# A change to a kernel

A Trainium2 kernel in raw Bass. Each change is traced through the code before it is run; then its result is given, and at the end why.

## The inputs

From the reference program:

~~~python
D_MODEL = 1024
BATCH = 1
SEQ = 1024
DEPTH = 1
D_MIX = D_MODEL
D_SGU = D_MIX // 2
SGU_GROUPS = 4
SGU_GROUP_DIM = D_SGU // SGU_GROUPS
CHUNK = 128
N_HEADS = 8
HEAD_DIM = (D_MIX - D_SGU) // N_HEADS
N_KV_HEADS = 2
GQA_GROUP = N_HEADS // N_KV_HEADS
ROT_DIM = HEAD_DIM // 4
ROPE_THETA = 500000.0
IDX_HEADS = 8
IDX_DIM = 64
TOPK_MAX = 256
Q_BLOCK = 128
D_FF = 4 * D_MODEL
EPS = 1e-6
COL_SIZES = (D_SGU, D_SGU,
             N_HEADS * HEAD_DIM,
             N_KV_HEADS * HEAD_DIM,
             N_KV_HEADS * HEAD_DIM,
             IDX_HEADS * IDX_DIM,
             IDX_DIM,
             IDX_HEADS)
D_IN = sum(COL_SIZES)
_first_inputs = first_inputs
_narrow_inputs = first_inputs
RWKV_WIDTH = D_MODEL // 2
RWKV_HEAD = 64
RWKV_HEADS = RWKV_WIDTH // RWKV_HEAD
DECAY_LORA = 64
AAA_LORA = 64
GATE_LORA = 128
LNX_EPS = 64e-5
DECAY_SCALE = math.exp(-0.5)
SSM_WIDTH = D_MODEL // 2
SSM_GROUP = 16
SSM_GROUPS = SSM_WIDTH // SSM_GROUP
SSM_STATE = 64
def setup_inputs(seed=0):
    out = dict(first_inputs(seed))
    for name, value in second_inputs(seed + 1).items():
        if name != "x":
            out[name + "_2"] = value
    return out
def setup_inputs(seed=0):
    import zlib
    import numpy as np
    out = dict(_drawn_inputs(seed))
    spreads = {}
    factors = {}
    for name, (base, spread) in spreads.items():
        noise = np.random.default_rng([zlib.crc32(name.encode()), seed]).standard_normal(out[name].shape)
        drawn = base * np.exp(spread * noise) if base else spread * noise
        out[name] = __import__('jax').numpy.asarray(drawn.astype(out[name].dtype))
    for name, factor in factors.items():
        out[name] = (out[name] * factor).astype(out[name].dtype)
    return out
~~~

## The kernel

This version passes the check below. Parts that the changes do not touch are left out, as marked.

~~~python
from contextlib import ExitStack, nullcontext
import numpy as np
import concourse.bass as bass
from concourse import mybir
P = 128
S = 1024
D = 1024
HALF = 512
KT = D // P
NT = S // P
D_SGU = 512
HEADS = 8
# ... lines 13 to 15 left out
FT = D_FF // P
# ... lines 17 to 19 left out
SHIFT_TILES = 14
# ... lines 21 to 37 left out
COLS = [
# ... lines 39 to 61 left out
        self.sem = nc.alloc_semaphore(name) if ctx is None else ctx.enter_context(nc.semaphore(name))
        self.n = 0
    def at(self, count):
        return self.n + count
class Share:
    def __init__(self, of, base, every=1):
        self.sem, self.of, self.base, self.every = of.sem, of, base, every
    def at(self, count):
        return self.of.n + self.base + self.every * count
# ... lines 71 to 75 left out
        self.psum = ctx.enter_context(nc.psum_tensor("psum", [P, 8, HALF], F32))
        self.ring = self.sbuf(ctx, "weight_ring", [P, RING, KT * P])
        self.cols = self.sbuf(ctx, "cols", [P, N_COLS])
# ... lines 79 to 82 left out
        self.slab_loaded = [self.flag(f"slab_loaded_{i}") for i in range(RING)]
        self.slab_used = self.flag("slab_used")
        self.slab_high = self.flag("slab_high")
        self.slab_split = self.flag("slab_split")
        self.tile_high = self.flag("tile_high")
        self.tile_split = self.flag("tile_split")
        self.part_free = self.flag("part_free")
        self.acc_free = self.flag("acc_free")
# ... lines 91 to 125 left out
    def stay_busy(self, pe, bank, times):
        for _ in range(times):
            pe.matmul(self.psum[:, bank, 0:P], self.const("ident"), self.const("ident"), start=True, stop=True)
# ... lines 129 to 133 left out
        at = COL_AT[name][0] + t
        return self.cols[:, at:at + n]
    def const(self, name):
        at, n = CONST_AT[name]
# ... lines 138 to 145 left out
    def wait(self, n=None):
        self.eng.wait_ge(self.of.sem, self.n if n is None else n)
# ... lines 148 to 151 left out
    sem, value = chain
# ... lines 153 to 164 left out
    weights, cols = after
# ... lines 166 to 169 left out
def rms_norm(nc, K, ctx, src, tiles, out, gain, bias=None, add=None, size=None, eps="eps",
             side=None, store=None):
# ... lines 172 to 280 left out
    psum = K.psum
# ... lines 282 to 297 left out
        _, after = K.turn_of_ring()
        by_pe = [s for s in range(FIRST_BY_PE, LATER) if (s - FIRST_BY_PE) % 2 == 0 or s > FIRST_BY_PE + 2 * (ALTERNATE - 1)]
        by_dve = [s for s in range(LATER) if s not in by_pe]
        at = {}
# ... lines 302 to 311 left out
                sp.dma_start(K.cols[:], K.dram["cols"]).then_inc(K.setup.sem, 16)
# ... lines 313 to 448 left out
        for f, many in ((landed[0], 16), (landed[1], 16), (K.load_done, 16), (K.slab_used, len(by_pe)), (K.sq_ready, KT),
                        (K.sq_used, KT), (K.pe_done, 4), (K.act_done, 4), (K.root_ready, 2), (row_kept, 2),
                        (w_val_landed, 16), (slab_added, len(by_dve))):
# ... lines 452 to 473 left out
def rotate_and_score(nc, K, x, parts, rot, cos, sin, packed, partner, score, val, w_idx, w_val, bits):
    N = 10
    weights = [K.dram["w_rot"][t] for t in ROT_ORDER]
    high, low = parts
    psum = K.psum
    used0, loaded0 = K.slab_used.n + RING, [f.n for f in K.slab_loaded]
    ahead, after = K.turn_of_ring()
# ... lines 481 to 485 left out
    with ExitStack() as ctx:
        w_high = K.sbuf(ctx, "weight_high", [P, 2, KT * P], F32R)
        w_low = K.sbuf(ctx, "weight_low", [P, 2, KT * P], F32R)
# ... lines 489 to 494 left out
        high0, split0, tile0, xhigh0, kept0 = K.slab_high.n, K.slab_split.n, K.tile_split.n, K.tile_high.n, K.acc_free.n + 2
# ... lines 496 to 502 left out
        def wait_used(eng, t):
            eng.wait_ge(K.slab_used.sem, used0 + t + 1)
# ... lines 505 to 514 left out
        with nc.Block(no_gpsimd_drain=True) as block:
# ... lines 516 to 656 left out
            def _(dve):
# ... lines 658 to 714 left out
                for t in range(N):
                    many = 2 * pairs_by_tile[t]
# ... lines 717 to 733 left out
    for f, many in ((mod_added, LATER), (unpacked, 32 * (N - len(LAST_ROTATED))), (values_made, NT),
                    (values_copied, NT)) + tuple((f, 16 * FIRST_BY_RING // 4) for f in landed):
# ... lines 736 to 742 left out
def select_and_gate(nc, K, parts, merged, score, bits, rot, found, cos, sin, packed):
    high, low = parts
# ... lines 745 to 752 left out
    ahead, after = K.turn_of_ring()
    assert ahead
    with ExitStack() as ctx:
# ... lines 756 to 760 left out
        w_high = K.sbuf(ctx, "weight_high", [P, 2, KT * P], F32R)
        w_low = K.sbuf(ctx, "weight_low", [P, 2, KT * P], F32R)
# ... lines 763 to 791 left out
        with nc.Block(no_gpsimd_drain=True) as block:
# ... lines 793 to 815 left out
            def _(pe):
                def tokens(n, k, first, last):
                    slot, cols, at = k // 2, slice(k % 2 * D_SGU, (k % 2 + 1) * D_SGU), slice(n * P, (n + 1) * P)
# ... lines 819 to 897 left out
            def _(act):
# ... lines 899 to 937 left out
                SQUARES = {4: 0, 6: 1, 7: 2, 8: 3, 12: 4, 16: 5, 17: 6, 18: 7}
# ... lines 939 to 1151 left out
def attend(nc, K, rot, val, never, found, out, gated):
# ... lines 1153 to 1159 left out
    banks = [(i, half) for i, (b, _) in enumerate(steps) for half in range(1 if b < 4 else 2)]
# ... lines 1161 to 1176 left out
        low = K.sbuf(ctx, "minus_max", [P, 2, HEADS])
# ... lines 1178 to 1189 left out
        psum = K.psum
# ... lines 1191 to 1468 left out
def mix_and_ffn(nc, K, x_twin, room_twin, hid_twin, weights, x_from, w_up, w_down, gain, bias, first, x_dram, kept, out=None, shared_block=None):
    OUTS, MIX, PAIRS, STEPS = 4, 2 * KT, FT // 2, 56
    SLOTS, REC = 6, 7 * HALF
    x_kept, p1_kept_dram, hid_dram, s2_dram = kept
    ahead, after = K.turn_of_ring()
    assert ahead
    halves = (slice(0, HALF), slice(HALF, S))
    (x, x_operand), (room, room_operand), (hid_b, hid_operand) = x_twin, room_twin, hid_twin
    psum = K.psum
    ones = K.const("ones")
# ... lines 1479 to 1483 left out
    if first:
        SQUARES = [("joined", KT), ("DVE", KT), ("DVE", OUTS), ("DVE", OUTS), ("DVE", OUTS), ("PE", KT), ("DVE", OUTS - 1),
                   ("PE", 1), ("PE", KT)]
        X2_0, X2_1, Y_0A, Y_1A, Y_1B, X3_1, Y_0E, Y_0L, X3_0 = range(9)
    else:
        SQUARES = [("DVE", OUTS), ("DVE", OUTS), ("DVE", OUTS), ("DVE", 2), ("PE", OUTS - 2)]
        Y_0A, Y_1A, Y_1B, Y_0E, Y_0L = range(5)
    begin, takers, counts = [], [], {"PE": 0, "DVE": 0}
    for who, many in SQUARES:
# ... lines 1493 to 1516 left out
    w_landed, tiles_by, w_adds_by = [], [], []
# ... lines 1518 to 1522 left out
    with ExitStack() as ctx:
# ... lines 1524 to 1527 left out
        pair_high, pair_low = pairs_operand[:, 0:KT * HALF], pairs_operand[:, KT * HALF:2 * KT * HALF]
        source = [(pair_high, pair_low), (late_operand[:, 0:KT * HALF], late_operand[:, KT * HALF:2 * KT * HALF])]
        flat_x, flat_r = (at[:].rearrange("p t s -> p (t s)") for at in (x, room))
        flat_x_operand, flat_r_operand = (at[:].rearrange("p t s -> p (t s)") for at in (x_operand, room_operand))
# ... lines 1532 to 1539 left out
        root_o_down, root_x_down, acc_early = parts[:, 0:2 * HALF], parts[:, 2 * HALF:4 * HALF], parts[:, 4 * HALF:5 * HALF]
# ... lines 1541 to 1560 left out
        (w_rounded, w_split, pair_rounded, pair_split) = K.slab_high, K.slab_split, K.tile_high, K.tile_split
        rounded0, split0, load0 = pair_rounded.n + MIX, pair_split.n + MIX, K.load_done.n
# ... lines 1563 to 1569 left out
        later_x_stored = K.shared_flag("ffn_later_x_stored")
# ... lines 1571 to 1574 left out
        SLABS, OPERANDS = MIX + PAIRS + 1, MIX + KT
# ... lines 1576 to 1581 left out
        tile_ended = Share(product, len(order))
# ... lines 1583 to 1593 left out
        def wait(eng, of, count):
            eng.wait_ge(of.sem, of.at(count))
# ... lines 1596 to 1603 left out
        loaded_next = [at + sum(16 if n < MIX else 32 for n in range(slot, SLABS, RING)) for slot, at in enumerate(loaded0)]
# ... lines 1605 to 1608 left out
        def wait_used(eng, n):
            if n < MIX:
                eng.wait_ge(K.slab_used.sem, used0 + n + 1)
            elif n == MIX:
                wait_product(eng, "p1", 0)
            else:
                wait_product(eng, "p2", n - MIX - 1)
        def wait_taken(eng, j):
            who, count = takers[j]
            wait(eng, {"PE": sq_summed, "DVE": acc_added}[who], count)
        def sq_at(j):
            if first and j < begin[Y_0A]:
                return tiles(flat_r, 8 + j % 2)
            if first and begin[X3_1] <= j < begin[Y_0E]:
                return tiles(pairs, 8 + j - begin[X3_1])
            return sq_down[j % 4]
# ... lines 1625 to 1634 left out
        def w_high(n):
            return parts_operand[:, (n % 2) * KT * P:(n % 2 + 1) * KT * P]
        def w_low(n):
# ... lines 1638 to 1641 left out
        def residual(h, t):
            return x[:, t, halves[h]]
        NORMED, AHEAD = OPERANDS + 5 + STEPS, SLABS + 2 * PAIRS + STEPS
        def next_high(h, t):
            return x_operand[:, t, halves[h]]
# ... lines 1647 to 1655 stand in the diff
                def load(n):
                    slot = n % RING
                    wait(sp, w_split, n - RING + 1)
                    if n < MIX:
                        sp.dma_start(K.ring[:, slot, :], weights[n % KT]).then_inc(K.slab_loaded[slot].sem, 16)
                        return
                    m = n - MIX
                    sp.dma_start(K.ring[:, slot, 0:HALF], w_up[max(m - 1, 0)][:, HALF:2 * HALF]) \
                        .then_inc(K.slab_loaded[slot].sem, 16)
                    sp.dma_start(K.ring[:, slot, HALF:2 * HALF], w_up[min(m, PAIRS - 1)][:, 0:HALF]) \
                        .then_inc(K.slab_loaded[slot].sem, 16)
                def keep_x(h):
# ... lines 1668 to 1671 left out
                    sp.dma_start(x_kept[:, :, halves[h]], x[:, :, halves[h]]).then_inc(x_stored.sem, 16)
# ... lines 1673 to 1783 left out
                for n in range(STEPS):
# ... lines 1785 to 1790 left out
                    if 50 <= n < 50 + RING and after is not None:
                        slab, cols = n - 50, after[1]
# ... lines 1793 to 1815 left out
            def _(pe):
# ... lines 1817 to 1873 left out
                def sum_squares(bank, group, begins=True, idle=0):
                    many = SQUARES[group][1]
                    for i in range(many):
                        j = begin[group] + i
                        K.stay_busy(pe, 4, idle)
                        wait(pe, sq_made, j + 1)
                        sum_of(bank, sq_at(j), begins=begins and i == 0, ends=i == many - 1).then_inc(sq_summed.sem, 1)
# ... lines 1881 to 1886 left out
                def early(what, m):
# ... lines 1888 to 1905 left out
                def down(what, n, u):
                    whi, wlo, hhi, hlo = sets[n % 2]
                    last = steps[n + 1][0] != what if n + 1 < STEPS else True
                    if what == "p65":
                        for slot, base, opens in ((1, 0, False), (0, OUTS, u == 0)):
                            for t in range(OUTS):
                                if slot == 0 and u == 0:
                                    wait(pe, c_added, t + 1)
                                pass_over(psum[:, base + t, :], (whi, wlo), slot * HALF + t * P, (hhi, hlo), slot, opens,
                                          u == PAIRS - 1, slot == 1).then_inc(tile_ended.sem, 1)
# ... lines 1916 to 1918 left out
                    for t in range(OUTS):
# ... lines 1920 to 1928 left out
                        mm.then_inc(tile_ended.sem, 1)
# ... lines 1930 to 1938 left out
                for m in range(PAIRS + 1):
                    wait(pe, w_split, MIX + m + 1)
# ... lines 1941 to 1990 left out
                sum_of(6, acc_early, ends=False)
# ... lines 1992 to 1998 stand in the diff
                def square(j, of):
                    if taken_first(j) is not None:
                        wait_taken(act, taken_first(j))
                    act.activation(sq_at(j), of, ACT.Square).then_inc(sq_made.sem, 1)
# ... lines 2003 to 2005 left out
                def log_of(to, bank):
                    logs.append(to)
                    act.activation(to, psum[:, bank, :], ACT.Ln, scale=1.0 / D, bias=K.col("eps")).then_inc(log_made.sem, 1)
                def root_of(to):
                    wait(act, log_made, len(logs))
                    act.activation(to, to, ACT.Exp, scale=-0.5).then_inc(root_made.sem, 1)
# ... lines 2012 to 2017 stand in the diff
                def round_source(half, k):
                    act.activation(tiles(source[half][0], k), room[:, k, halves[half]], ACT.Copy).then_inc(pair_rounded.sem, 1)
                def round_w(n):
                    act.wait_ge(K.slab_loaded[n % RING].sem, landed(n))
                    wait(act, w_split, 2)
                    wait_used(act, n - 2)
                    act.activation(w_high(n), K.ring[:, n % RING, :], ACT.Copy).then_inc(w_rounded.sem, 1)
# ... lines 2025 to 2036 left out
                def square_first_x(t):
                    act.wait_ge(added.sem, added0 + t + 1)
                    act.activation(tiles(o, t), residual(0, t), ACT.Square).then_inc(sq_made.sem, 1)
# ... lines 2040 to 2050 left out
                def shift_h(half, k):
                    if half == 0:
                        act.wait_ge(pair_split.sem, split0 + k + 1)
# ... lines 2054 to 2244 left out
                for n in range(STEPS):
# ... lines 2246 to 2258 left out
                    if 43 <= n < 47:
# ... lines 2260 to 2264 left out
                        square(begin[Y_1A] + t, tiles(y22, t) if first else residual(1, OUTS + t))
                    if n == 49:
                        for t in range(OUTS):
                            wait(act, c_added, 2 * OUTS + t + 1)
                            square(begin[Y_1B] + t, tiles(y12, t) if first else residual(1, t))
                    if n == 50:
                        load_log_table(3)
                    if n == 51:
                        wait(act, summed, 4 if first else 3)
                        root(((root_o_down if first else root_x_down)[:, halves[1]], 4))
# ... lines 2275 to 2280 stand in the diff
                        square(begin[Y_0E] + t, psum[:, t, :])
                        if t == 2:
                            load_log_table(0)
                    wait(act, sq_summed, 2)
                    root((root_o_down[:, halves[0]], 6))
                    for t in range(KT):
                        square_x(X3_0, 0, t, 3 * KT + t + 1)
# ... lines 2288 to 2299 stand in the diff
                    for t in range(KT):
                        round_normed(0, t, KT + t)
                else:
                    for t in range(OUTS):
                        wait(act, c_added, 3 * OUTS + t + 1)
                        square(begin[Y_0E] + t, residual(0, OUTS + t))
                        if t == 1:
                            load_log_table(2)
                    wait(act, sq_summed, counts["PE"])
                    root((root_x_down[:, halves[0]], 6))
# ... lines 2310 to 2339 left out
            def _(dve):
                def rest(high, low, of):
                    return dve.tensor_tensor(out=low, in0=of, in1=plain(high), op=ALU.subtract)
                def split_w(n):
# ... lines 2344 to 2346 left out
                    dve.tensor_copy(w_high(n), K.ring[:, n % RING, :]).then_inc(w_rounded.sem, 1)
                    rest_of_w(n)
                def rest_of_w(n):
                    wait(dve, w_rounded, n + 1)
                    rest(w_high(n), w_low(n), K.ring[:, n % RING, :]).then_inc(w_split.sem, 1)
                def wait_root(count):
                    wait(dve, root_made, count)
# ... lines 2354 to 2368 left out
                def add_square(group, i, to, opens):
                    j = begin[group] + i
                    wait(dve, sq_made, j + 1)
                    if opens:
                        dve.tensor_copy(to, sq_at(j)).then_inc(acc_added.sem, 1)
# ... lines 2374 to 2495 left out
                def rest_of_down(n):
                    whi, wlo, hhi, hlo = sets[n % 2]
# ... lines 2498 to 2514 left out
                def add_second(h, t, count):
                    add_scaled(h, t, output_of(h, t), 40, count, tmp_down, root_o_down, ALU.add if t < OUTS else ALU.subtract)
# ... lines 2517 to 2636 left out
                for n in range(STEPS):
                    if n == 16:
                        for t in range(OUTS):
                            wait(dve, tile_ended, tiles_by[14] + t + 1)
# ... lines 2641 to 2653 left out
                    if n == 49:
                        for t in range(OUTS):
                            wait(dve, tile_ended, tiles_by[47] + t + 1)
# ... lines 2657 to 2684 left out
                    if first and n >= 51:
                        for t in {51: (0,), 52: (1, 2), 53: (3, 4), 54: (5, 6), 55: (7,)}[n]:
                            add_second(1, t, 2 * KT + t)
# ... lines 2688 to 2692 left out
                    if n + 2 < STEPS:
                        add_down_weights(n + 2)
                if first:
                    def normed(half, t):
                        dve.scalar_tensor_tensor(out=hid_b[:, 2 * t + half, :], in0=residual(half, t), scalar=out(t),
                                                 in1=root_x_down[:, halves[half]], op0=ALU.mult, op1=ALU.mult) \
                            .then_inc(h_made.sem, 1)
# ... lines 2700 to 2728 stand in the diff
                        add_output(residual(0, OUTS + t), residual(0, OUTS + t), t, ALU.subtract)
                        if 1 <= t <= 2:
                            add_square(Y_0E, t - 1, acc_early, False)
                    wait(dve, dw_split, STEPS)
# ... lines 2733 to 2739 stand in the diff
                    (w_added_up, 3 * PAIRS + w_adds_by[-1]), (seeded, PAIRS), (c_made, 2 * PAIRS + (3 if first else 4) * OUTS), (t_hid, 3 * PAIRS),
                    (early_added, 0 if first else 3 * OUTS),
                    (sq_made, len(takers)), (acc_added, counts["DVE"]), (sq_summed, counts["PE"]), (tmp_made, made[0]),
                    (summed, 4 if first else 3), (root_made, 8 if first else 4), (log_made, 8 if first else 4),
                    (added, 4 * KT if first else MIX), (stored, 16 * KT if first else 0),
                    (later_x_stored, 16 if first else 0),
# ... lines 2746 to 2748 left out
        f.n += many
    for n in range(SLABS):
        K.slab_loaded[n % RING].n += 16 if n < MIX else 32
    for b, f in enumerate(p1_stored):
# ... lines 2753 to 2771 left out
def shift_and_features(nc, K, h, parts, parts_dram, decay_dram, gate_dram, mag, s5_dram, w_ahead, block):
    dram = K.dram
    high, low = parts
    gate, bonus = h[:, 0:WT, :], h[:, WT:2 * WT, :]
# ... lines 2776 to 2787 stand in the diff
    for j in range(WT):
        PE_EVENTS += [("rates", j, 0)] + ([("bonus", j - 1)] if j else []) + [("rates", j, 1), ("sums", j)]
# ... lines 2790 to 2803 left out
    with ExitStack() as ctx:
        def buf(name, shape):
            return K.sbuf(ctx, name, list(shape))
        w_high = K.sbuf(ctx, "weight_high", [P, 2, KT * P], F32R)
        w_low = K.sbuf(ctx, "weight_low", [P, 2, KT * P], F32R)
# ... lines 2809 to 2816 left out
        dt, are, small, em, theta, turns, cos, sin, half, t0, t1, nr, ar, ai, rden, cr, ci = (
            buf(n, (P, M)) for n in (
                "dt", "are", "dt_are", "expm1", "theta", "theta_turns", "cos_theta", "sin_theta", "sin_half", "s5_t0",
                "s5_t1", "nr", "abar_re", "abar_im", "rden", "coef_re", "coef_im"))
# ... lines 2821 to 2851 left out
        early = [K.shared_flag(f"landed_{g}") for g in range(2)]
# ... lines 2853 to 2865 left out
        def at(g):
            return slice(g * HALF, (g + 1) * HALF)
        def rkv(j, g):
            base = 1 + 3 * (j % 2)
            return [zm[:, base + i, at(g)] for i in range(3)]
# ... lines 2871 to 2877 stand in the diff
            eng.wait_ge(K.posted.sem, mixed0 + n + 1)
        def steps_of(n):
            j, i = (n - 4) // 3, (n - 4) % 3
            return (j, i) if n >= 4 and j < WT else (None, None)
        with nullcontext():
            @block.vector
            def _(dve):
                c = Chain(dve, K.dve_done)
                def done(event, ins):
                    assert c.step(ins) == dve_at[event]
# ... lines 2888 to 2894 stand in the diff
                    t, to = SHIFT_ORDER[n], zm[:, room_of(n), 1:S]
                    dve.wait_ge(K.acc_free.sem, free0 + n + 1)
                    dve.scalar_tensor_tensor(out=to, in0=banks(n).rearrange("p b f -> p (b f)")[:, 0:S - 1],
                                             scalar=K.col("mu", t), in1=to, op0=ALU.mult, op1=ALU.add) \
                        .then_inc(K.posted.sem, 1)
                def rates_and_run(j, g):
                    k = rkv(j, g)[1]
                    wait_mixed(dve, 3 + 3 * j)
                    if j:
                        dve.wait_ge(early[g].sem, early0[g] + EARLY * j)
# ... lines 2905 to 2912 left out
                    done(("before", j, g), dve.tensor_tensor(out=tmp[:, g, :], in0=run[:, g, :], in1=rate[:, g, :],
                                                             op=ALU.subtract))
# ... lines 2915 to 3024 left out
                def inputs_to_state(o):
                    if o == 0:
                        for g in range(2):
                            dve.wait_ge(early[g].sem, early0[g] + EARLY * WT)
# ... lines 3029 to 3081 left out
                        dve.tensor_tensor(out=first, in0=first, in1=skip_at[rows].rearrange("p (s q) c -> p s q c", q=2), op=ALU.add).then_inc(skip_added.sem, 1)
                done("one_less", dve.tensor_scalar(one_less[:], K.col("mu", 0, SHIFT_TILES), -1.0, 1.0, op0=ALU.mult,
# ... lines 3084 to 3090 stand in the diff
                        guard(j, 0)
                        guard(j, 1)
                    if n < SHIFT_TILES:
# ... lines 3094 to 3132 left out
            def _(sp):
                def load(n):
                    sp.wait_ge(K.slab_split.sem, split0 + n - RING + 1)
# ... lines 3136 to 3138 left out
                def load_next(slot):
                    sp.wait_ge(K.slab_split.sem, split0 + N - RING + slot + 1)
# ... lines 3141 to 3192 left out
                for n in range(N):
# ... lines 3194 to 3205 left out
                    if n >= SHIFT_TILES:
                        t = n - SHIFT_TILES
                        sp.wait_ge(K.acc_free.sem, free0 + n + 1)
# ... lines 3209 to 3229 left out
                for g in range(2):
                    sp.wait_ge(early[g].sem, early0[g] + EARLY * WT)
# ... lines 3232 to 3234 left out
            @block.tensor
            def _(pe):
# ... lines 3237 to 3253 stand in the diff
                    cols = slice(k * P, (k + 1) * P)
                    whi, wlo = w_ahead[n]
                    for m, (w, x) in enumerate(((whi, high), (whi, low), (wlo, high))):
                        mm = pe.matmul(banks(n)[:, g, :], w[:, cols], x[:, k, at(g)],
                                       start=(k == 0 and m == 0), stop=(k == KT - 1 and m == 2))
                    if g == 0 and k == KT - 1:
                        mm.then_inc(K.slab_used.sem, 1)
                def first_two():
# ... lines 3262 to 3267 stand in the diff
                            if k:
                                part_of_half(1, g, k - 1)
# ... lines 3270 to 3274 left out
                def rates(j, g):
                    cols = slice(j * P, (j + 1) * P)
                    if j or g:
                        pe.wait_ge(act_sem, act_at["a", j - (g == 0), 1 - g])
                    pe.matmul(psum[:, 4, :], up[0:64, 0, cols], zm[0:64, 0, at(g)], start=True, stop=True)
# ... lines 3280 to 3315 left out
                for n in range(N):
# ... lines 3317 to 3321 left out
                    if n == 25:
                        lags()
# ... lines 3324 to 3329 stand in the diff
                                gate_lora(j, g)
                    j, i = (n - 3) // 3, (n - 3) % 3
# ... lines 3332 to 3341 left out
            def _(act):
# ... lines 3343 to 3345 left out
                def keep(n):
                    wait_used(act, n)
                    if n < SHIFT_TILES:
                        t = SHIFT_ORDER[n]
                        if n >= 8:
                            j = (n - 2) // 3 - 2
                            for g in range(2):
                                act.wait_ge(early[g].sem, early0[g] + EARLY * (j + 1))
                            act.wait_ge(dve_sem, dve_at["bonus", j, 1, 1])
                        act.activation(zm[:, room_of(n), :], banks(n), ACT.Identity, scale=one_less[:, t:t + 1]) \
                            .then_inc(K.acc_free.sem, 1)
                    else:
                        t = n - SHIFT_TILES
                        if t < 2:
                            for g in range(2):
                                act.wait_ge(early[g].sem, early0[g] + EARLY * (WT - 1))
# ... lines 3362 to 3364 left out
                        act.activation(stage(t), banks(n), ACT.Sigmoid).then_inc(K.acc_free.sem, 1)
# ... lines 3366 to 3374 left out
                def square(j, g):
                    act.wait_ge(dve_sem, dve_at["kk", j, g])
                    if j:
                        act.wait_ge(dve_sem, dve_at["beta_end", j - 1, g])
                        act.wait_ge(early[g].sem, early0[g] + EARLY * j)
                    done(("square", j, g), act.activation(norm[:, g, :], kk[:, g, :], ACT.Square))
                def exps(j, g):
                    act.wait_ge(dve_sem, dve_at["before", j, g])
# ... lines 3383 to 3412 left out
                for n in range(N):
# ... lines 3414 to 3417 left out
                    if n == 22:
                        for g in range(2):
                            act.wait_ge(early[g].sem, early0[g] + EARLY * WT)
# ... lines 3421 to 3435 left out
                    if n >= 3 and j < WT:
# ... lines 3437 to 3441 left out
                            square(j, 1)
                            exps(j, 0)
# ... lines 3444 to 3450 stand in the diff
                    (early[0], EARLY * WT), (early[1], EARLY * WT), (late[0], LATE * WT), (late[1], LATE * WT),
                    (gates_stored[0], 8 * GATE_TILES), (gates_stored[1], 8 * GATE_TILES)):
        f.n += many
    for n in range(N):
        K.slab_loaded[n % RING].n += 16
def split_proj(dve, K, n, w_parts):
    dve.wait_ge(K.slab_loaded[n].sem, K.slab_loaded[n].n + 16)
    split(dve, (K.slab_high.sem, K.slab_high.n + n + 1), K.ring[:, n, 0:WT * P], w_parts[:, proj_slot(n, 0), :],
          w_parts[:, proj_slot(n, 1), :]).then_inc(K.slab_split.sem, 1)
def proj_slot(n, part):
    return 2 - 2 * (n % 2) + part
def rwkv_chunks(nc, K, parts_dram, con, decay, y, bonus, gate, room, more_room, u_tokens, u_dram, block, w_parts):
    H, LEVELS = HEADS, 4
    TURNS = 4
    with ExitStack() as ctx:
# ... lines 3466 to 3490 left out
        low = buf("a_low", (P, H, CH))
# ... lines 3492 to 3507 left out
        idle = buf("idle", (P, 3))
        log_of_eps = buf("log_of_eps", (P, 1))
        psum = K.psum
# ... lines 3511 to 3522 left out
        def bank_heads(bank, n=HD):
# ... lines 3524 to 3535 left out
        with nullcontext():
# ... lines 3537 to 3553 left out
            def _(pe):
# ... lines 3555 to 3560 left out
                def scores(n, jj):
                    x = parts[:, n % 2]
                    if jj == 0:
# ... lines 3564 to 3569 left out
                        banks = (6, 7)
                    else:
# ... lines 3572 to 3576 left out
                        banks = (4, 5)
                    for jp in range(2):
                        j = 2 * jj + jp
                        for c in range(2):
                            for odd in range(2):
                                cols = slice(jp * 256 + c * P, jp * 256 + (c + 1) * P)
# ... lines 3583 to 4106 left out
N_MASKS = (N_R - S) // P
def u2_tokens(nc, K, parts, room, con, decay, decay_dram, block):
    high, low = parts
    used0, loaded0 = K.slab_used.n, [f.n for f in K.slab_loaded]
    ahead, after = K.turn_of_ring()
    assert ahead and WT == RING
    with ExitStack() as ctx:
        K.sbuf(ctx, "gates_under_way", [P, 2 * S - 18 * CH])
        w_high = K.sbuf(ctx, "u_weight_high", [P, WT, KT * P], F32R)
        K.sbuf(ctx, "table_under_way", [P, 7, S])
        w_low = K.sbuf(ctx, "u_weight_low", [P, WT, KT * P], F32R)
# ... lines 4118 to 4122 left out
        high0, split0, ready0, copied0 = K.slab_high.n, K.slab_split.n, K.pe_done.n, K.act_done.n
        with nullcontext():
            @block.sync
            def _(sp):
# ... lines 4127 to 4130 left out
                for half, rows in enumerate((slice(0, HD), slice(HD, P))):
                    for at, to in ((0, 2 - 2 * half), (2, 2 * half), (4, 4)):
                        many = 2 if at < 4 else N_MASKS - 4
# ... lines 4134 to 4188 left out
def rwkv_output(nc, K, out, y, parts, w_parts, g_a, gate_dram, s5, s5_dram, u_dram, last_tile, block):
    N, B = KT, BLOCK
# ... lines 4191 to 4193 left out
    psum = K.psum
    used0, loaded0 = K.slab_used.n + RING, [f.n for f in K.slab_loaded]
    high0, split0, tile0, xhigh0 = K.slab_high.n, K.slab_split.n, K.tile_split.n, K.tile_high.n
    free0, gated0, load0, pool0 = K.acc_free.n + 2, K.posted.n + 2, K.load_done.n, K.pool_done.n
    ahead, after = K.turn_of_ring()
# ... lines 4199 to 4201 left out
    squared, normed, var_copied = (last_tile[n] for n in ("squared", "normed", "var_copied"))
    with nullcontext():
        landed = [K.shared_flag(f"landed_{n}") for n in range(4)]
        landed0 = [f.n for f in landed]
        def w_high(n):
            return w_parts[:, proj_slot(n, 0), :]
        def w_low(n):
# ... lines 4209 to 4220 left out
        def banks(n):
            return psum[:, 2 * (n % 2):2 * (n % 2) + 2, :]
        def wait_used(eng, n):
            eng.wait_ge(K.slab_used.sem, used0 + n + 1)
# ... lines 4225 to 4328 left out
    for f, many in ((K.slab_used, N), (K.slab_high, N), (K.slab_split, N), (K.tile_high, BY_ACT + WT), (K.tile_split, 2 * WT), (late_rounded, WT - BY_ACT),
                    (K.acc_free, N), (K.posted, N), (K.load_done, 16 * LOADS), (K.pool_done, 1), (landed[0], 16),
                    (landed[1], 16)):
# ... lines 4332 to 4334 left out
def ssm_blocks(nc, K, s5, u, y, block):
    mag, table, q, win_t, toeplitz = s5
    N, B, QUADS = SSM_TILES, BLOCK, SSM_TILES // 4
    psum = K.psum
    with ExitStack() as ctx:
# ... lines 4340 to 4344 left out
        idle = K.sbuf(ctx, "idle", [P, 1])
# ... lines 4346 to 4348 left out
        at, last_four = {}, {"outputs_ready": out_ready, "y_made": y_made}
# ... lines 4350 to 4498 left out
    N, ACCS, width = 2 * KT, 3, WT * P
    LAST = N - 1
    used0, accfree0, post0 = K.slab_used.n, K.acc_free.n + 2, K.posted.n + 2
    high0, split0, xhigh0, tile0 = K.slab_high.n, K.slab_split.n, K.tile_high.n, K.tile_split.n
# ... lines 4503 to 4505 left out
    psum = K.psum
    weights = [K.dram["w_glu"][n // 2 + KT * (n % 2)] for n in range(N)]
    ahead, after = K.turn_of_ring()
# ... lines 4509 to 4515 left out
        w_high = K.sbuf(ctx, "weight_high", [P, 2, width], F32R)
        w_low = K.sbuf(ctx, "weight_low", [P, 2, width], F32R)
        high, low = K.pair(ctx, "ys", [P, WT, S])
# ... lines 4519 to 4639 left out
    for f, many in ((K.slab_used, N), (K.acc_free, N), (K.posted, KT), (K.slab_high, N), (K.slab_split, N),
                    (K.tile_high, WT), (K.tile_split, WT)) + tuple((f, 16) for f in landed):
# ... lines 4642 to 4646 left out
        K = Core(nc, ctx, dram)
        full, narrow = KT * P, WT * P
        K.ring_order = [
            (dram["w_ada"], full), ([dram["w_rot"][t] for t in ROT_ORDER], full), (dram["w_v"], full),
            (dram["w_out"], full), ([dram["w_shift"][t] for t in SHIFT_ORDER], full), (dram["w_u2"], full),
            (dram["w_rwkv_proj"], narrow), ([dram["w_glu"][n // 2 + KT * (n % 2)] for n in range(2 * KT)], narrow),
            (dram["w_out2"], full),
        ]
        K.passing = []
# ... lines 4656 to 4746 left out
        at, n = CONST_AT[name]
# ... lines 4748 to 4781 left out
    cols = np.concatenate([columns(vec[name]) for name, _ in COLS], axis=1)
# ... lines 4783 to 4801 left out
        at = R_AT[name][0] + i * m.shape[1]
# ... lines 4803 to 4833 left out
def kernel(**inputs):
# ... lines 4835 to 4838 left out
    dram = {k[3:]: nc.dram_tensor(k, a.shape, mybir.dt.from_np(a.dtype), kind="ExternalInput").ap()
            for k, a in arrays.items()}
    name, shape = _OUT
    dram["out"] = nc.dram_tensor(name, shape, F32, kind="ExternalOutput").ap()
# ... lines 4843 to 4845 left out
~~~

## The check

Each version is built for the chip and then run in the instruction-level simulator with its race detector on. The run must end, and the outputs must be finite and agree with the reference within bounds. A version can fail by a data race, a semaphore race, a deadlock, NaN or inf, wrong values, a read of memory that it has not written, or a refusal by the build. The simulator fills memory that was never written with NaN and refuses most reads of bytes that still belong to an earlier tile.

## Change 1, to the kernel above

~~~diff
--- before.py
+++ after.py
@@ -1647,9 +1647,18 @@
         def next_low(h, t):
             return hid_operand[:, 2 * t + h, :]
         def next_w(n):
-            at = slice(n * KT * P, (n + 1) * KT * P)
-            return pair_high[:, 0:4 * HALF][:, at], pair_high[:, 4 * HALF:8 * HALF][:, at]
-        ahead_of_next = [next_w(n) for n in range(2)] if first else None
+            at = (8, 12, 0)[n] * HALF
+            return flat_r_operand[:, at:at + 2 * HALF], flat_r_operand[:, at + 2 * HALF:at + 4 * HALF]
+        BEGUN = 2
+        squares_before = sq_made.n
+        def sum_last_squares(pe, many):
+            for t in many:
+                K.stay_busy(pe, 6, 2)
+                pe.wait_ge(sq_made.sem, squares_before + begin[X3_0] + t + 1)
+                pe.matmul(psum[:, 4, :], ones, sq_at(begin[X3_0] + t), start=t == 0, stop=t == KT - 1).then_inc(sq_summed.sem, 1)
+        def sum_later_squares(pe):
+            sum_last_squares(pe, range(4, KT))
+        ahead_of_next = ([next_w(n) for n in range(3)], BEGUN, sum_later_squares) if first else None
         with nc.Block(no_gpsimd_drain=True) if shared_block is None else nullcontext(shared_block) as block:
             @block.sync
             def _(sp):
@@ -1992,7 +2001,7 @@
                 sum_squares(6, Y_0L, begins=False)
                 if first:
                     sum_squares(5, X3_1)
-                    sum_squares(7, X3_0, idle=2)
+                    sum_last_squares(pe, range(4))
             @block.scalar
             def _(act):
                 relus = [0]
@@ -2012,6 +2021,10 @@
                 def root(which):
                     log_of(*which)
                     root_of(which[0])
+                def round_next_w(n):
+                    act.wait_ge(K.slab_loaded[n].sem, loaded_next[n] + 16)
+                    wait(act, tile_ended, tiles_by[STEPS - 2])
+                    act.activation(next_w(n)[0], K.ring[:, n, :], ACT.Copy).then_inc(w_rounded.sem, 1)
                 def round_normed(h, t, count):
                     wait(act, h_made, 2 * KT + count + 1)
                     act.activation(next_high(h, t), hid_b[:, 2 * t + h, :], ACT.Copy).then_inc(pair_rounded.sem, 1)
@@ -2275,6 +2288,8 @@
                     if first and n >= 52:
                         for t in {52: (0,), 53: (1, 2), 54: (3, 4), 55: (5, 6, 7)}[n]:
                             square_x(X3_1, 1, t, 2 * KT + t + 1)
+                            if n == 55 and t < 7:
+                                round_next_w(t - 5)
                 if first:
                     for t in range(OUTS):
                         wait(act, tile_ended, tiles_by[STEPS - 2] + t + 1)
@@ -2288,12 +2303,15 @@
                         if t == 1:
                             wait(act, sq_summed, KT + 2)
                             root((root_x_down[:, halves[1]], 5))
-                    wait(act, later_x_stored, 16)
-                    for t in range(KT):
+                        if t == 3:
+                            wait(act, later_x_stored, 16)
+                            for early in range(BEGUN):
+                                round_normed(1, early, early)
+                    for t in range(BEGUN, KT):
                         round_normed(1, t, t)
                         if t == 3:
                             wait(act, sq_summed, 2 * KT + 2)
-                            log_of(root_x_down[:, halves[0]], 7)
+                            log_of(root_x_down[:, halves[0]], 4)
                         if t == 5:
                             root_of(root_x_down[:, halves[0]])
                     wait(act, stored, 16 * KT)
@@ -2700,29 +2718,35 @@
                     def rest_of_normed(half, t, count):
                         dve.wait_ge(pair_rounded.sem, pair_rounded.at(NORMED + count + 1))
                         rest(next_high(half, t), next_low(half, t), hid_b[:, 2 * t + half, :]).then_inc(pair_split.sem, 1)
-                    def split_next_w(n):
+                    def rest_of_next_w(n):
                         high, low = next_w(n)
-                        dve.wait_ge(K.slab_loaded[n].sem, loaded_next[n] + 16)
-                        dve.tensor_copy(high, K.ring[:, n, :]).then_inc(w_rounded.sem, 1)
                         wait(dve, w_rounded, AHEAD + n + 1)
                         rest(high, low, K.ring[:, n, :]).then_inc(w_split.sem, 1)
+                    def normed_tiles(half, many):
+                        for t in many:
+                            normed(half, t)
+                            if t > many[0]:
+                                rest_of_normed(half, t - 1, (1 - half) * KT + t - 1)
+                        rest_of_normed(half, many[-1], (1 - half) * KT + many[-1])
+                    rest_of_next_w(0)
                     for t in range(OUTS - 1):
                         add_square(Y_0E, t, acc_early, False)
-                    wait(dve, tile_ended, tiles_by[STEPS - 1])
-                    split_next_w(0)
-                    split_next_w(1)
-                    wait_root(6)
-                    for t in range(KT):
-                        add_second(0, t, 3 * KT + t)
+                    rest_of_next_w(1)
                     wait(dve, dw_split, STEPS)
                     wait(dve, dh_split, STEPS)
-                    for half, root_at in ((1, 7), (0, 8)):
-                        wait_root(root_at)
-                        for t in range(KT + 1):
-                            if t < KT:
-                                normed(half, t)
-                            if t:
-                                rest_of_normed(half, t - 1, (1 - half) * KT + t - 1)
+                    dve.wait_ge(K.slab_loaded[2].sem, loaded_next[2] + 16)
+                    dve.tensor_copy(next_w(2)[0], K.ring[:, 2, :]).then_inc(w_rounded.sem, 1)
+                    rest_of_next_w(2)
+                    wait_root(6)
+                    for t in range(6):
+                        add_second(0, t, 3 * KT + t)
+                    wait_root(7)
+                    normed_tiles(1, range(BEGUN))
+                    for t in range(6, KT):
+                        add_second(0, t, 3 * KT + t)
+                    normed_tiles(1, range(BEGUN, KT))
+                    wait_root(8)
+                    normed_tiles(0, range(KT))
                 else:
                     for t in range(OUTS):
                         wait(dve, tile_ended, tiles_by[STEPS - 2] + t + 1)
@@ -2733,7 +2757,7 @@
                     wait_root(4)
                     for t in range(KT):
                         write_out(0, t)
-    for f, many in ((w_rounded, AHEAD + (2 if first else 0)), (w_split, AHEAD + (2 if first else 0)),
+    for f, many in ((w_rounded, AHEAD + (3 if first else 0)), (w_split, AHEAD + (3 if first else 0)),
                     (pair_rounded, NORMED + (2 * KT if first else 0)), (pair_split, NORMED + (2 * KT if first else 0)),
                     (product, len(order) + tiles_by[-1]), (kept_by_act, 3 * PAIRS + 3 * OUTS), (relus_done, 4 * PAIRS),
                     (hidden_made, 4 * PAIRS), (h_made, (4 if first else 2) * KT), (h_shifted, 2 * KT if first else 0), (t_made, 4), (x_stored, 32),
@@ -2776,12 +2800,14 @@
     N = SHIFT_TILES + GATE_TILES
     psum = K.psum
     used0, loaded0 = K.slab_used.n + RING, [f.n for f in K.slab_loaded]
-    high0, split0, tile0 = K.slab_high.n - 2, K.slab_split.n - 2, K.tile_split.n - 2 * KT
+    high0, split0, tile0 = K.slab_high.n - len(w_ahead[0]), K.slab_split.n - len(w_ahead[0]), K.tile_split.n - 2 * KT
     free0, mixed0, load0 = K.acc_free.n + 2, K.posted.n + 2, K.load_done.n
     pe_sem, act_sem, dve_sem = K.pe_done.sem, K.act_done.sem, K.dve_done.sem
     pe0, act0, dve0 = K.pe_done.n, K.act_done.n, K.dve_done.n
     ahead, after = K.turn_of_ring()
     assert ahead
+    w_ahead, begun, sum_later_squares = w_ahead
+    AHEAD = len(w_ahead)
     PE_EVENTS = [("gate", j, g) for j in range(WT) for g in range(2)]
     ACT_EVENTS = ["gate_in", "decay_in"] + [("gate", j, g) for j in range(WT) for g in range(2)]
     DVE_EVENTS = ["one_less"]
@@ -2871,7 +2897,8 @@
         def stage(t):
             return zm[:, t % 2, :]
         def banks(n):
-            return psum[:, 2 * (n % 2):2 * (n % 2) + 2, :]
+            at = 4 + 2 * n if n < 2 else 2 * (n % 2)
+            return psum[:, at:at + 2, :]
         def wait_used(eng, n):
             eng.wait_ge(K.slab_used.sem, used0 + n + 1)
         def wait_mixed(eng, n):
@@ -2888,7 +2915,8 @@
                     c.wait()
                 def split_w(n):
                     dve.wait_ge(K.slab_loaded[n % RING].sem, loaded0[n % RING] + 16 * (n // RING + 1))
-                    wait_used(dve, n - 2)
+                    if n - 2 >= AHEAD:
+                        wait_used(dve, n - 2)
                     split(dve, (K.slab_high.sem, high0 + n + 1), K.ring[:, n % RING, :], w_high[:, n % 2, :],
                           w_low[:, n % 2, :]).then_inc(K.slab_split.sem, 1)
                 def mix(n):
@@ -3084,7 +3112,7 @@
                                                    op1=ALU.add))
                 dve.wait_ge(K.load_done.sem, load0 + 32)
                 for n in range(N):
-                    if n + 2 < N:
+                    if AHEAD <= n + 2 < N:
                         split_w(n + 2)
                     j, i = steps_of(n)
                     if i == 1:
@@ -3237,17 +3265,18 @@
                 c = Chain(pe, K.pe_done)
                 def product(n, inside=None):
                     pe.wait_ge(K.slab_split.sem, split0 + n + 1)
-                    if n < SHIFT_TILES + 2:
+                    if n >= SHIFT_TILES + 2:
+                        pe.wait_ge(K.acc_free.sem, free0 + n - 1)
+                    elif n >= 4:
                         wait_mixed(pe, n - 2)
-                    else:
-                        pe.wait_ge(K.acc_free.sem, free0 + n - 1)
+                    whi, wlo = w_ahead[n] if n < AHEAD else (w_high[:, n % 2, :], w_low[:, n % 2, :])
                     for k in range(KT):
                         if k == KT // 2 and inside:
                             inside()
                         cols = slice(k * P, (k + 1) * P)
-                        for m, (w, x) in enumerate(((w_high, high), (w_high, low), (w_low, high))):
+                        for m, (w, x) in enumerate(((whi, high), (whi, low), (wlo, high))):
                             for g in range(2):
-                                mm = pe.matmul(banks(n)[:, g, :], w[:, n % 2, cols], x[:, k, at(g)],
+                                mm = pe.matmul(banks(n)[:, g, :], w[:, cols], x[:, k, at(g)],
                                                start=(k == 0 and m == 0), stop=(k == KT - 1 and m == 2))
                     mm.then_inc(K.slab_used.sem, 1)
                 def part_of_half(n, g, k):
@@ -3262,6 +3291,8 @@
                     pe.wait_ge(K.slab_split.sem, split0 + 2)
                     for g in (1, 0):
                         for k in range(KT + 1):
+                            if g == 1 and k == begun:
+                                sum_later_squares(pe)
                             if k < KT:
                                 pe.wait_ge(K.tile_split.sem, tile0 + (1 - g) * KT + k + 1)
                                 part_of_half(0, g, k)
@@ -3324,6 +3355,7 @@
                     if n == 2:
                         pe.wait_ge(K.load_done.sem, load0 + 32)
                         pe.wait_ge(act_sem, act_at["decay_in"])
+                        wait_mixed(pe, 1)
                     if n in (2, 3):
                         for j in (2 * n - 4, 2 * n - 3):
                             for g in range(2):
@@ -3444,7 +3476,7 @@
                         if i == 2:
                             invert(j)
                             exps(j, 1)
-    for f, many in ((K.slab_used, N), (K.slab_high, N - 2), (K.slab_split, N - 2),
+    for f, many in ((K.slab_used, N), (K.slab_high, N - AHEAD), (K.slab_split, N - AHEAD),
                     (K.acc_free, N), (K.posted, SHIFT_TILES), (K.load_done, 32 + 16 * LOADS), (win_turned, 2), (lag_made, 1), (stage_copied, 16),
                     (skip_added, 2), (stage_stored, 96), (made_stored, 16), (K.pe_done, len(PE_EVENTS)),
                     (K.act_done, len(ACT_EVENTS)), (decay_stored, 32 * WT),
~~~

### Trace

1. Hunks, in order.
- `next_w(n)` moves from `pair_high` to `flat_r_operand`, for three slabs. `sum_last_squares` is new: bank 4 holds the sum, `stay_busy` writes bank 6, and `sq_made` and `sq_summed` are used.
- PE tail: `sum_squares(7, X3_0, idle=2)` becomes `sum_last_squares(pe, range(4))`.
- ACT: `round_next_w(0)` and `(1)` are added at step 55. Two `round_normed` calls move up into the X3_0 loop, and the log reads bank 4 instead of 7.
- DVE tail: reordered. The wait on `tiles_by[STEPS - 1]` goes, and slab 2 is copied by DVE.
- Totals for `w_rounded` and `w_split` go from 2 to 3 ahead.
- Next function: `w_ahead` is unpacked and `AHEAD` = 3. `banks(0)` is banks 4,5 and `banks(1)` is banks 6,7. Waits in `split_w`, `product` and at `n == 2` change. `first_two` calls `sum_later_squares` at `k == begun`. Flag totals become `N - AHEAD`.

2. Addresses of `next_w`. One slab is KT*P = 1024 = 2*HALF columns. Slab 0 takes 8..10 high and 10..12 low, in units of HALF. Slab 1 takes 12..14 and 14..16. Slab 2 takes 0..2 and 2..4. `flat_r_operand` is 8*1024 columns = 16 units, so all fit and none overlap.

3. Is the old content of units 8..16 finished? `round_next_w` waits `tiles_by[STEPS - 2]`. The line `wait(dve, tile_ended, tiles_by[14] + t + 1)` at n == 16 shows that `tiles_by[n]` counts through step n, so all of step 54 has ended. The definition of `sets` is left out. If units 8..16 are the even set, step 55 does not read them. The printed lines neither break nor prove this.

4. Slab 2 in units 0..4: DVE writes it after its own `add_second(1, t, ...)` of step 55 and after `wait(dve, dw_split, STEPS)`. The removed `tiles_by[STEPS - 1]` wait covered the old place in `pair_high`. The owner of units 0..4 is left out. No fault can be asserted from the printed lines.

5. Counts of `w_rounded`: slabs 0 and 1 come from ACT as AHEAD+1 and AHEAD+2, slab 2 from DVE as AHEAD+3. Can DVE's increment come before ACT's? DVE runs `rest_of_next_w(1)`, which waits AHEAD+2, before it copies slab 2, so the order holds. Totals are AHEAD+3. In the next function `high0` and `split0` subtract `len(w_ahead[0])` = 3, taken before the tuple is unpacked, so `w_ahead[0]` is the list of slabs. These close.

6. Next function's slots. `split_w` starts at slab 3, and `n - 2` = 1 < 3 skips the `wait_used`. Slab 3 goes to `w_high[:, 1]`, which slab 1 does not occupy. Slab 4 has n-2 = 2, also in `w_ahead`. Slab 5 waits for use of slab 3, which last held its slot. Bank reuse: `product(2)` uses banks 0,1, free of products 0 and 1. `product(4)` waits `wait_mixed(2)`, so mix(2) is finished. The slots and banks close.

7. Flags for the moved squares. `squares_before = sq_made.n` is stored before the totals are added, so the late call in `first_two` uses the right base. Tiles 4..7 are summed after two half-1 products of each of slabs 0 and 1. ACT issues `round_normed(1, 0)` and `(1, 1)` at t == 3 of X3_0, before squares 4..7 need the later takers. DVE does `normed_tiles(1, range(2))` after `wait_root(7)`, and root 7 needs sq_summed KT+2, available from the first X3_1 sums. No cycle appears there.

8. Numbers on `sq_summed`. ACT's own waits read 2 for bank 6, KT+2 = 10 for bank 5 and 2*KT+2 = 18 for X3_0. So after Y_0L the value is 2, after X3_1 it is 10, after four tiles of X3_0 it is 14, and after all eight it is 18. Bank 4 is complete at 18, as `log_of(..., 4)` requires. Product 0 of half 0 writes bank 4 only after `tile_split` for half 0, which follows root 8 and hence that log. Product 0 of half 1 writes bank 5, and its tiles follow root 7, hence the log of bank 5. Both close.

9. Bank 6. `sum_squares(6, Y_0L, begins=False)` finishes the sum in bank 6. ACT reads it in `wait(act, sq_summed, 2)` then `root((root_o_down[:, halves[0]], 6))`, which is an `Ln` of `psum[:, 6, :]`. What does PE do after 2? It runs `sum_squares(5, X3_1)` and then `sum_last_squares(pe, range(4))`.

10. First trip, t = 0: the first statement is `K.stay_busy(pe, 6, 2)`, two matmuls `pe.matmul(self.psum[:, bank, 0:P], ident, ident, start=True, stop=True)`. They write columns 0..127 of bank 6 on all partitions. Only then comes `pe.wait_ge(sq_made.sem, squares_before + begin[X3_0] + 1)`. That wait would order PE after ACT's log, because the X3_0 squares follow `root(..., 6)` on ACT, but it stands after the dummy matmuls.

11. Do the X3_1 waits order it? X3_1 is group 5, Y_0E 6, Y_0L 7, X3_0 8. The X3_1 squares are issued on ACT at steps 52..55, before Y_0E and Y_0L. PE has already waited for Y_0L's square, a larger `sq_made` value, so each X3_1 wait is met already. With idle=0 those eight sums touch only bank 5. None of them waits on `log_made` or `root_made`.

12. So after `sq_summed` = 2, ACT's read of bank 6 and PE's write of bank 6 go ahead independently. The eight X3_1 matmuls give ACT time in practice, but no semaphore stands between. The Trainium skill's PSUM page says that a TensorE write and a ScalarE read on one bank and quadrant must be kept apart by semaphores, and that the hardware does not arbitrate. Before the change the same idle matmuls went to bank 4 and the X3_0 sum to bank 7, so neither touched bank 6. For t ≥ 1 the preceding `sq_made` wait of t-1 covers the log, so only t = 0 is open.

13. Neighbouring case: `stay_busy` on bank 6 in the late call, before product 1 half 0 opens bank 6, is all PE in order. Product 1 half 1 uses bank 7. These close.

14. Weighing: the slabs, counts and product banks hold as far as they are printed. The one access with no ordering is the idle pair on bank 6 at t = 0 against ACT's `Ln` of bank 6. It exists on every schedule as a missing edge, and a collision in time is only possible. The forecast is a data race on PSUM bank 6; the remaining doubt is whether a hidden line or the simulated timing covers it.

Verdict before the run: it fails with a data race (chance of passing: 27 in 100).

### Result

The version failed with a data race.

~~~text
PsumBankConflict: PSUM bank conflict (core 0): Activation READ(psum) and the earlier PE WRITE(psum) both use PSUM bank 6, partitions 0-31, and nothing orders them: the earlier instruction is PE instruction #4659 and engine Activation is only synchronized with PE instructions through #4649.
Prior Instruction I-9172 :  PE Matmult out=[dt.float32@psum_set+3072:[[4096, 128], [1, 128]]] in=[dt.float32@consts_set:[[640, 128], [1, 128]], dt.float32@consts_set:[[640, 128], [1, 128]]] start_tensor_calc=True stop_tensor_calc=True tile_size=(128, 128) tile_position=(0, 0) 
Current Instruction I-10506 : ACT Activation wait:S[ffn_square_summed]>=2 out=[dt.float32@weight_parts_set:[[4096, 128], [1, 512]]] in=[dt.float32@psum_set+3072:[[4096, 128], [1, 512]], dt.float32@cols_set+235:[[238, 128], [1, 1]], 0.0009765625, 0] func=ActivationFunctionType.Ln  update:S[ffn_log_made]++1
~~~

## Trying a fix

Step 10 of the trace found this: PE #4659 is likely the second idle matmul at t = 0, while the `Ln` of bank 6 waits only `ffn_square_summed` >= 2, which reaches #4649. The idle pair needs bank 4 there, as before the change; its sum has not opened yet.

~~~diff
--- before.py
+++ after.py
@@ -1654,5 +1654,5 @@
         def sum_last_squares(pe, many):
             for t in many:
-                K.stay_busy(pe, 6, 2)
+                K.stay_busy(pe, 6 if t else 4, 2)
                 pe.wait_ge(sq_made.sem, squares_before + begin[X3_0] + t + 1)
                 pe.matmul(psum[:, 4, :], ones, sq_at(begin[X3_0] + t), start=t == 0, stop=t == KT - 1).then_inc(sq_summed.sem, 1)
~~~

At t = 0 the idle pair writes bank 4, as it did before the change, and the next matmul there has `start=True`, so the sum starts clean. From t = 1 the preceding `sq_made` wait puts bank 6 after its `Ln`. No count moves and PE gains no wait, so no deadlock comes from the patch. The risk is a fault hidden behind this one, such as an owner of `flat_r_operand` or a bank reader in left-out lines. Chance of passing: 77 in 100.

The patched version passed the check.

The run confirms that moving only the first idle pair to bank 4 cures the fault, though the patched version was not run on a chip. Nothing is given up: eight idle pairs remain, no wait is added, and the late call still uses bank 6. That bank 4 has no other unfinished reader at t = 0 rests partly on left-out lines; the pass found none.

## Why change 1 failed

The Trainium skill's PSUM page asks for a semaphore between a TensorE write and a ScalarE read of one bank and quadrant. Before the change bank choice kept them apart: idle matmuls in 4, sum in 7.

On a chip an overlap would be a bank collision, not arbitrated, and the read mostly gets wrong data; an idle write landing first would replace columns 0..127 of the sum. No chip run is shown.

The trace in hindsight. The forecast was right, and steps 9 to 12 decided it.

Step 7 is false in "after two half-1 products of each of slabs 0 and 1". At `k == begun`, with `begun` 2, slab 0 has had k = 0 and 1, but `part_of_half(1, g, k - 1)` has run only for k = 0 of slab 1: two and one. Its "available from the first X3_1 sums" is loose as well: `KT + 2` = 10 is reached only with the eighth X3_1 sum, as step 8 counts.

Steps 3 and 4 rested on left-out lines, the definition of `sets` and the owner of units 0..4. The patched version changes neither placement and passed, so the checker found no fault there. The doubt in step 14 about a hidden edge is settled: the message says nothing orders the pair.

To carry over. When a change moves filler matmuls to another PSUM bank, check which reads and writes by ScalarE or VectorE touch that bank in the quadrants the fillers write, and whether each is ordered against the first filler, not just against the real matmul behind it.
